# A change to a kernel

A Trainium2 kernel in raw Bass. Each change is traced through the code before it is run; then its result is given, and at the end why.

## The inputs

From the reference program:

~~~python
D_MODEL = 1024
BATCH = 1
SEQ = 256
DEPTH = 1
NSA_WIDTH = D_MODEL // 2
POOL_WIDTH = D_MODEL // 4
SGU_WIDTH = D_MODEL // 4
MIX_WIDTH = NSA_WIDTH + POOL_WIDTH + SGU_WIDTH
NSA_HEADS = 8
NSA_KV_GROUPS = 2
HEADS_PER_GROUP = NSA_HEADS // NSA_KV_GROUPS
HEAD_DIM = NSA_WIDTH // NSA_HEADS
KV_WIDTH = NSA_KV_GROUPS * HEAD_DIM
GATE_WIDTH = NSA_HEADS * 3
CMP_STRIDE = 16
CMP_LEN = 2 * CMP_STRIDE
CMP_HIDDEN = 2 * HEAD_DIM
SEL_BLOCK = 64
SEL_TOPK = 16
N_LOCAL_SEL = 2
SEL_RATIO = SEL_BLOCK // CMP_STRIDE
SEL_AGG = (1.0, 2.0, 2.0, 2.0, 1.0)
FORCE_SCORE = 1e9
WINDOW = 512
Q_BLOCK = 128
REL_BUCKETS = 32
REL_MAX_DIST = 1024
POOL_WINDOWS = (2, 4, 8, 16)
POOL_GROUPS = len(POOL_WINDOWS)
POOL_CH = POOL_WIDTH // POOL_GROUPS
SGU_GROUPS = 4
SGU_CH = SGU_WIDTH // SGU_GROUPS
SGU_CHUNK = 128
IN_WIDTHS = (NSA_WIDTH, KV_WIDTH, KV_WIDTH, KV_WIDTH, KV_WIDTH, KV_WIDTH, KV_WIDTH,
             GATE_WIDTH, POOL_WIDTH, SGU_WIDTH, SGU_WIDTH)
MEM_LEN = 256
def setup_inputs(seed=0):
    out = dict(first_inputs(seed))
    for name, value in second_inputs(seed + 1).items():
        if name != "x":
            out[name + "_2"] = value
    return out
def setup_inputs(seed=0):
    import zlib
    import numpy as np
    out = dict(_drawn_inputs(seed))
    spreads = {}
    factors = {'cmp_b1': 8.0,
     'cmp_b2': 8.0,
     'sgu_norm_b': 8.0,
     'conv_b': 6.794,
     'norm_mix_2': 5.807,
     'gdn_norm_2': 8.0,
     'dsa_q_norm_2': 8.0,
     'dsa_k_norm_2': 8.0,
     'conv_dw_b_2': 8.0,
     'conv_ln_g_2': 64.0,
     'conv_ln_b_2': 43.938,
     'norm_mem_2': 8.0,
     'norm_cross_2': 8.0,
     'xa_q_norm_2': 8.0,
     'xa_k_norm_2': 8.0,
     'norm_mlp_2': 15.185}
    for name, (base, spread) in spreads.items():
        noise = np.random.default_rng([zlib.crc32(name.encode()), seed]).standard_normal(out[name].shape)
        drawn = base * np.exp(spread * noise) if base else spread * noise
        out[name] = __import__('jax').numpy.asarray(drawn.astype(out[name].dtype))
    for name, factor in factors.items():
        out[name] = (out[name] * factor).astype(out[name].dtype)
    return out
~~~

## The kernel

This version passes the check below. Parts that the changes do not touch are left out, as marked.

~~~python
from contextlib import ExitStack
import numpy as np
import concourse.bass as bass
from concourse import mybir
F32 = mybir.dt.float32
F32R = mybir.dt.float32r
ALU = mybir.AluOpType
ACT = mybir.ActivationFunctionType
AX = mybir.AxisListType.X
P = 128
SEQ = 256
TT = SEQ // P
# ... lines 13 to 16 left out
HEADS = 8
GROUPS = 2
HG = HEADS // GROUPS
HEAD_ORDER = tuple(g * HG + i for i in range(HG) for g in range(GROUPS))
DK = 64
CMP_STRIDE = 16
CMP_LEN = 32
NCMP = SEQ // CMP_STRIDE - 1
# ... lines 25 to 51 left out
    at, out = 0, {}
# ... lines 53 to 56 left out
PAR, NPAR = columns([
    ("gains", 8 * KD), ("cmp_pos", 2 * CMP_PAIRS), ("cmp_b1", 2), ("cmp_w2", 128), ("cmp_b2k", 1),
    ("cmp_b2v", 128), ("relb", HEADS), ("pool_w", 128), ("pool_scale", 2), ("sgu_g", 256), ("sgu_b", 256),
# ... lines 60 to 72 left out
GAIN = {n: i for i, n in enumerate(["mix", "memkv", "mem", "ffn", "mix2", "mem2", "cross", "mlp"])}
def shape_constants():
# ... lines 75 to 79 left out
    row, col = i[:, None], i[None, :]
    same = row // CHUNK == col // CHUNK
# ... lines 82 to 96 left out
    for g, w in enumerate(POOL_WINDOWS):
# ... lines 98 to 123 left out
def plan():
    tiles = []
# ... lines 126 to 128 left out
    tiles.extend((n,) for n in ("q0", "q1", "bias_row", "kcvc", "kskw", "vsvw", "gates", "pool", "u", "v", "cmp_h", "cmp_kv"))
# ... lines 130 to 135 left out
    tiles.extend(("cmp_pT", t) for t in range(TT))
    tiles.extend(("pT", t, h) for h in range(HEADS) for t in range(TT))
# ... lines 138 to 145 left out
    tiles.extend((n,) for n in ("ug0", "ug1", "cq", "ck", "abw", "ab", "dq", "dqi", "dk"))
# ... lines 147 to 157 left out
    tiles.extend((n, t) for n in ("kA", "vA", "kk", "qk") for t in range(TT))
# ... lines 159 to 165 left out
    tiles.extend((n, t) for n in ("gu", "gw") for t in range(TT))
# ... lines 167 to 200 left out
def block_kernel(nc, a, out):
    ctx = ExitStack()
    with ctx:
# ... lines 204 to 225 left out
        accs = [ctx.enter_context(nc.psum_tensor(f"acc{b}", [P, 512], F32)) for b in range(4)]
        bias_rows_dram = nc.dram_tensor("bias_rows_scratch", [HEADS, DIST_COLS], F32, kind="Internal").ap()
# ... lines 228 to 231 left out
        def cut(at, *shape):
            n = int(np.prod(shape))
            assert at + n <= ARENA
            v = arena[:, at:at + n]
            if len(shape) == 1:
                return v
            names = "abcd"[:len(shape)]
            return v.rearrange(f"p ({' '.join(names)}) -> p {' '.join(names)}", **dict(zip(names, shape)))
# ... lines 240 to 250 left out
        tiles, units, fills = plan()
        TILE = {n: i for i, n in enumerate(tiles)}
        UNIT = {n: i for i, n in enumerate(units)}
        FILL = {n: i for i, n in enumerate(fills)}
        tile_full = sem("tile_full")
        tile_read = [sem(f"tile_read{b}") for b in range(NB)]
        acc_full = sem("acc_full")
# ... lines 258 to 264 left out
        def drained(name):
            return tile_read[TILE[name] % NB], TILE[name] // NB + 1
        def reader(name):
            return tile_read[TILE[name] % NB]
        def acc(name):
            return accs[FILL[name] % 4]
        def acc_filled(name):
            return acc_full, FILL[name] + 1
        def acc_drained(name):
            return acc_read, FILL[name] + 1
# ... lines 275 to 281 left out
        SPLIT = {u: i for i, u in enumerate(split_units)}
# ... lines 283 to 292 left out
        ACTS = {n: i for i, n in enumerate(act_parts)}
# ... lines 294 to 298 left out
        LOWS = {n: i for i, n in enumerate(n for n in act_parts if n not in low_drains)}
# ... lines 300 to 310 left out
            return slot_of(name).rearrange(
                f"p s ({' '.join(names)}) -> p s {' '.join(names)}", **dict(zip(names, shape)))
        def loaded(name):
            return unit_loaded[UNIT[name] % RING], 16 * (UNIT[name] // RING + 1)
        params_in = sem("params_in")
        consts_in = sem("consts_in")
        first_params_in = sem("first_params_in")
        first_consts_in = sem("first_consts_in")
        x_in = [sem(f"x_in{t}") for t in range(TT)]
        mem_in = sem("mem_in")
        hots_in = sem("hots_in")
        bias_rows_out = sem("bias_rows_out")
        bias_tile_in = sem("bias_tile_in")
        gain_in = sem("post_gain_in")
        shifted_in = sem("kv_shifted_in")
        squares = sem("squares_summed")
        rstd_ready = sem("rstd_ready")
        normed = sem("x_normed_ready")
        x_done = sem("x_updated")
        blocks_ready = sem("cmp_blocks_ready")
        scored = sem("scores_biased")
        neg_max = sem("neg_max_ready")
        exped = sem("exp_done")
        weighed = sem("probs_weighed")
        sgu_stat = sem("sgu_stats_ready")
        sgu_rstd = sem("sgu_rstd_ready")
        sgu_normed = sem("sgu_normed_ready")
        masked_ws = sem("sgu_weights_masked")
        pooled = sem("pool_diff_ready")
        cmp_biases = sem("cmp_bias_ready")
        dve_chain = sem("dve_chain")
        act_chain = sem("act_chain")
        pool_chain = sem("pool_chain")
        gated = sem("ffn_gated")
        gate_act = sem("ffn_gate_act")
        tap2 = sem("ffn_tap2")
        out_done = sem("out_done")
        heads_done = sem("heads_attended")
        across_sq = sem("across_squares_ready")
        across_done = sem("across_normed")
        row_squares = sem("row_squares_ready")
        row_roots = {tag: sem(f"row_roots_{tag}") for tag in ("l", "xk", "o")}
        scaled_o = sem("gdn_o_scaled")
        level_masked = sem("level_masked")
        first_invT = sem("first_invT_ready")
        xq_squares = sem("xq_squares_ready")
        mem2_in = sem("mem2_in")
        tap3 = sem("gdn_last_tap")
        silu_done = sem("gdn_silu_done")
        idx_sum = sem("index_scores_summed")
        idx_causal = sem("index_scores_causal")
        picked = sem("topk_picked")
        dmask_ready = sem("dsa_mask_ready")
        d_max = sem("dsa_neg_max")
        d_exp = sem("dsa_exp_done")
        d_weighed = sem("dsa_probs_weighed")
        softplus_ln = sem("softplus_ln_ready")
        decay_sum = sem("decay_summed")
        decay_exp = sem("decay_exps_ready")
        rows_ready = sem("gate_rows_ready")
        gamma_diff = sem("gamma_exponents")
        gamma_exp = sem("gamma_exp_done")
        gamma_ready = sem("gammas_masked")
        kb_ready = sem("kb_ready")
        qe_ready = sem("qe_ready")
        v_news = sem("v_new_ready")
        conv_out = sem("conv31_done")
        conv_out_low = sem("conv31_first_half_done")
        conv_sq_ready = sem("ln_squares_ready")
        conv_norm = sem("ln_normed")
        conv_mix = sem("conv_mix_ready")
        x_max = sem("cross_neg_max")
        x_weighed = sem("cross_probs_weighed")
        relu_sq = sem("mlp_squared")
        relu_high = sem("mlp_square_high")
        mix_tail = sem("mix_tail_ready")
        qT = cut(0, 4, SEQ)
        toeplitz = cut(1024, HEADS, SEQ)
# ... lines 389 to 395 stand in the diff
        cmp_kT = cut(6656, NCMP)
        cmp_v = cut(6672, P)
        gates = cut(6800, TT, HEADS, 3)
        cmp_bias = cut(6848, TT, HEADS, NCMP)
        cmp_p = cut(7088, TT, HEADS, 32)
        cmp_pT = cut(7600, GROUPS, SEQ)
        soft = cut(8112, TT, 3, HEADS, 4)
        bias_rows = cut(8304, 384)
        probs = [[cut(8704 + (2048 if t else 0) + h * (512 if t else 256), 2, P * (t + 1)) for h in range(HEADS)]
                 for t in range(TT)]
        uT = cut(14848, 2, SEQ)
        v_n = cut(15360, TT, SEQ)
        v_g = cut(15872, TT, SEQ)
        kmT = cut(16384, KD, SEQ)
        vm = cut(18432, TT, D)
        hots = cut(16384, DIST_COLS)
        pool_a = cut(17408, 2, 272)
        pool_b = cut(17952, 2, 272)
        pool_c = cut(18496, 2, 272)
        pool_s = cut(19040, 2, SEQ)
        pool_d = cut(19552, 2, SEQ)
        qmT = cut(0, KD, SEQ)
        mprobs = [cut(2048 + 1024 * t, MEM_HEADS, SEQ) for t in range(TT)]
        mprobsT = cut(24576, MEM_HEADS, TT, SEQ)
        msoft = small[:, 0:TT * 3 * MEM_HEADS].rearrange("p (t k h) -> p t k h", t=TT, k=3)
        conv = [cut(512 * i, 2, SEQ) for i in range(3)]
        act_g = [cut(1536 + 256 * i, SEQ) for i in range(2)]
        prod = [cut(2048 + 256 * i, SEQ) for i in range(2)]
        prod_s = [cut_split(16384 + 512 * i, 2, SEQ) for i in range(4)]
        at_rest = cut_split(4096, 2, KD, SEQ)
        act_s = {"mix": (cut_split(12800, KD, SEQ), cut_split(24576, KD, SEQ)),
                 "memkv": (cut_split(24576, KD, SEQ), cut_split(3072, KD, SEQ)),
                 "mix2": (cut_split(24576, KD, SEQ), cut_split(7168, KD, SEQ))}
        act_s.update({stage: (at_rest[:, 0], at_rest[:, 1]) for stage in
                      ("out", "mem", "wo", "ffn", "out2", "cross", "xwo", "mlp")})
        slot_of_unit, held_before, in_slot = {}, {}, {}
        phases = ((SPLIT_INPUTS, (None, 20480, 8704)), (("mk", "mv"), (None, 20480)),
                  (("out", "mq", "wo", "up", "down"), (None, 20480, 12288, 8192)),
                  (SPLIT_INPUTS_2 + ("qkv", "z"), (None, 20480)),
                  (("out2", "xq", "xwo", "m1", "m2"), (None, 12352, 20480, 8192)))
        for kinds, slots in phases:
            phase_units = [u for u in split_units if (u if isinstance(u, str) else u[0]) in kinds]
            for i, u in enumerate(phase_units):
                at = slots[i % len(slots)]
                slot_of_unit[u] = extra_slot.rearrange("p (s n) -> p s n", s=2) if at is None else cut_split(at, 2, 2048)
                overlapping = [v for v, where in in_slot.items() if where == at or None not in (where, at)
                               and abs(where - at) < 4096]
                held_before[u] = max(overlapping, key=split_units.index) if overlapping else None
                in_slot[u] = at
        def slot_of(name):
            return slot_of_unit[name]
        cqT = cut(0, 2, SEQ)
        ckvT = cut(512, SEQ)
        kidxT = cut(768, SEQ)
        dqT = cut(1024, 2, SEQ)
        dqiT = cut(1536, 2, SEQ)
        dkT = cut(2048, SEQ)
        dv = cut(19576, TT, DK)
        dsq = cut(2432, 2, SEQ)
        dsk = cut(2944, SEQ)
        w_idx = cut(3968, TT, 4)
        ab_cols = small[:, 0:TT * 8].rearrange("p (t n) -> p t n", t=TT)
        top8 = cut(3976, TT, 8)
        dsoft = cut(19704, TT, 2, DSA_HEADS)
        idx_score = [cut(4096 + 256 * t, P * (t + 1)) for t in range(TT)]
        dmask = [cut(4608 + 256 * t, P * (t + 1)) for t in range(TT)]
        relu_l = [[cut(5120 + 1024 * t + 512 * par, 2, P * (t + 1)) for par in range(2)] for t in range(TT)]
        dprobs = [cut(at, DSA_HEADS, P * (t + 1)) for t, at in enumerate((19720, 25600))]
        dprobsT = [cut(4096, 2, TT, SEQ), cut(20480, 2, TT, SEQ)]
        gate_s = cut(10240, 2, SEQ)
        y_pad = cut(10752, 2, CONV_TAPS - 1 + SEQ)
        conv_y = cut(11328, 2, SEQ)
        conv_sq = cut(11840, 2, SEQ)
        conv_term = [cut(9216 + SEQ * i, SEQ) for i in range(2)]
        qkv = cut(12352, 12, SEQ)
        zT = cut(16448, GDN_HEADS, SEQ)
        gate_rows = cut(15424, 4, SEQ)
        row_tmp = cut(17472, 2, SEQ)
# ... lines 474 to 499 left out
        ACROSS = {n: i for i, n in enumerate(chunk2)}
# ... lines 501 to 504 left out
        STATI = {n: i for i, n in enumerate(STATS)}
# ... lines 506 to 508 left out
        hT_free = {"mix": None, "memkv": full(("v",)), "mem": acc_filled(("mv", 3)), "ffn": full(("mq", 3))}
        hT_free.update({"mix2": full(("up", FFN_PAIRS - 1)), "mem2": full(("z", 1)), "cross": acc_filled(("xv", 1)),
# ... lines 511 to 522 left out
        for u in units:
# ... lines 524 to 526 left out
            if last_unit[product] == u:
                LAST_OF_UNIT[u] = acc_filled((product, 1 if product == "xv" else 3))
# ... lines 529 to 602 left out
        def _(pool):
# ... lines 604 to 623 left out
            pool.dma_start(bias_rows_dram[:, 0:384], bias_rows[0:HEADS, :]).then_inc(bias_rows_out, 16)
            pool.wait_ge(bias_rows_out, 16)
            pool.dma_start(toeplitz, bass.AP(tensor=bias_rows_dram.tensor, offset=bias_rows_dram.offset,
                                             ap=[[1, P], [DIST_COLS, HEADS], [1, SEQ]])).then_inc(bias_tile_in, 16)
# ... lines 628 to 636 left out
            for g, w in enumerate(POOL_WINDOWS):
                dst = spare[g]
                link(pool.tensor_tensor(dst[:, :, 16:272], src[:, :, 16:272], src[:, :, 16 - w // 2:272 - w // 2], ALU.add))
                half = slice(64 * (g % 2), 64 * (g % 2) + 64)
# ... lines 641 to 695 left out
            for level in range(LEVELS):
                if level == 1:
                    pool.wait_ge(*full(("do",)))
                elif level == 2:
# ... lines 700 to 708 left out
        def _(act):
# ... lines 710 to 714 left out
            def square(name, views):
                if STATI[name]:
                    act.wait_ge(squares, STATI[name])
                for j, v in enumerate(views):
# ... lines 719 to 749 left out
            for i in range(2):
                name = (f"q{i}",)
                drain(name, qT[:, 2 * i:2 * i + 2, :], halves(name), scale=DK ** -0.5).then_inc(reader(name), 1)
# ... lines 753 to 757 left out
            for g in range(GROUPS):
                src = kcvcT[DK * g:DK * g + DK]
                act.dma_start(pairs[0:DK, :, g, :], src).then_inc(shifted_in, 16)
                act.dma_start(pairs[DK:P, :, g, 0:SEQ - 1], src[:, :, 1:SEQ]).then_inc(shifted_in, 16)
# ... lines 762 to 764 left out
            drain(("vsvw",), values.rearrange("p j t d -> p t j d"),
# ... lines 766 to 783 left out
            for t in range(TT):
                for h in HEAD_ORDER:
                    n += 1
                    act.wait_ge(neg_max, n + t + 1)
                    if h == 0:
                        for hh in range(HEADS):
                            ins = act.activation(cmp_p[:, t, hh, 0:NCMP], cmp_p[:, t, hh, 0:NCMP], ACT.Exp,
# ... lines 791 to 801 left out
            for t in range(TT):
                for half in range(2):
                    f = ("mv", 2 * t + half)
                    act.wait_ge(*acc_filled(f))
                    act.activation(vm[:, t, 512 * half:512 * half + 512], acc(f)[:, :], ACT.Copy).then_inc(acc_read, 1)
# ... lines 807 to 811 left out
            for i in range(2):
                act.wait_ge(*acc_filled(("o", i)))
            act.wait_ge(mix_tail, 1)
            act.wait_ge(*drained(("pool_out",)))
            for c in MIX_ORDER:
                high_mix("out", c, mixT[:, 2 * c:2 * c + 2, :] if c >= 2 else
                         acc(("o", c))[:, :].rearrange("p (c t) -> p c t", c=2))
            high_parts(upto(("mq", 1)))
            def post_squares(product, stage):
                for t in range(TT):
                    act.wait_ge(*acc_filled((product, 2 * t + 1)))
                    square((stage, t), [acc((product, 2 * t + half))[:, :] for half in range(2)])
# ... lines 824 to 835 left out
            m = HEADS * TT + TT
# ... lines 837 to 1019 left out
            for t in range(TT):
                act.wait_ge(*acc_filled(("xv", t)))
                act.activation(xv[:, t, :], acc(("xv", t))[:, :], ACT.Copy).then_inc(acc_read, 1)
# ... lines 1023 to 1071 left out
        def _(dve):
# ... lines 1073 to 1083 left out
            def drain_norm(stage):
# ... lines 1085 to 1088 left out
                def low_rows(t, half):
                    high, low = act_s[stage]
                    at = slice(4 * half, 4 * half + 4), slice(P * t, P * t + P)
# ... lines 1092 to 1118 left out
            dve.tensor_copy(bias_rows[0:HEADS, :], bank(("bias_row",))[0:HEADS, 0:384]).then_inc(reader(("bias_row",)), 1)
# ... lines 1120 to 1122 left out
            for kv in range(2):
                for g in range(GROUPS):
                    v = pairs[:, kv, g, :].rearrange("p (c j e) -> p j c e", j=8, e=2)
                    for hi in range(2):
                        ins = dve.tensor_tensor(blocks[:, kv, 8 * hi:8 * hi + 8, g, :], v[:, :, hi:hi + NCMP, 0],
                                                pos[:, kv, 8 * hi:8 * hi + 8].unsqueeze(2).broadcast_to([P, 8, NCMP]), ALU.add)
# ... lines 1129 to 1141 left out
            name = ("cmp_kv",)
            dve.wait_ge(*full(name))
            dve.tensor_scalar(cmp_kT, bank(name)[:, 0:NCMP], parc("cmp_b2k"), None, ALU.add)
            for j in range(4):
                rows_j = slice(32 * j, 32 * j + NCMP)
                ins = dve.tensor_tensor(cmp_v[rows_j, :], bank(name)[rows_j, 64:64 + P], parc("cmp_b2v")[rows_j, :], ALU.add)
            ins.then_inc(reader(name), 1)
            scale_rows("memkv", lambda t: xn[:, t, :])
            dve.memset(cmp_bias[:, 0, :, :], MASKED).then_inc(cmp_biases, 1)
            dve.wait_ge(bias_tile_in, 16)
            dve.wait_ge(cmp_biases, 1)
            for t in range(TT):
                first = P * t + P - CMP_LEN
                n = first // CMP_STRIDE + 1
                dve.tensor_copy(cmp_bias[:, t, :, 0:n], toeplitz[:, :, 0:first + 1:CMP_STRIDE][:, :, ::-1]
                                ).then_inc(cmp_biases, 1)
            dve.wait_ge(cmp_biases, 3)
            for t in range(TT):
                if t == 0:
                    dve.memset(cmp_p.rearrange("p t h c -> p (t h c)"), 0.0).then_inc(scored, 1)
                    dve.wait_ge(scored, 1)
                for g in range(GROUPS):
                    name = ("cmp_s", t, g)
                    hs = slice(HG * g, HG * g + HG)
                    dve.wait_ge(*full(name))
                    dve.tensor_tensor(cmp_p[:, t, hs, 0:NCMP],
                                      bank(name)[:, 0:HG * NCMP].rearrange("p (h c) -> p h c", h=HG),
                                      cmp_bias[:, t, hs, :], ALU.add).then_inc(reader(name), 1)
                dve.wait_ge(*drained(name))
                link(dve.tensor_reduce(soft[:, t, 0, :, 0], cmp_p[:, t, :, 0:NCMP], AX, ALU.max))
                dve.tensor_scalar(soft[:, t, 0, :, 0], soft[:, t, 0, :, 0], MASKED / 2, -1.0, ALU.max, ALU.mult
                                  ).then_inc(neg_max, 1)
                for h in HEAD_ORDER:
                    name = ("s", t, h)
                    n = P * (t + 1)
                    dve.wait_ge(*full(name))
                    dve.tensor_tensor(probs[t][h], bank(name)[:, 0:2 * n].rearrange("p (j s) -> p j s", j=2),
                                      toeplitz[:, h, 0:n][:, ::-1].unsqueeze(1).broadcast_to([P, 2, n]), ALU.add
                                      ).then_inc(reader(name), 1)
                    dve.wait_ge(*drained(name))
                    dve.tensor_reduce(soft[:, t, 0, h, 1:3], probs[t][h], AX, ALU.max, negate=True).then_inc(neg_max, 1)
                low_parts(upto(("mk", 0)) + t)
            name = ("pool_out",)
            dve.wait_ge(*full(name))
            dve.tensor_tensor(mixT[:, 4:6, :], bank(name)[:, :].rearrange("p (c t) -> p c t", c=2),
                              parc("pool_scale").unsqueeze(2).broadcast_to([P, 2, SEQ]), ALU.mult).then_inc(reader(name), 1)
            name = ("sgu_out",)
            dve.wait_ge(*full(name))
            for c in range(2):
                ins = dve.tensor_tensor(mixT[:, 6 + c, :].rearrange("p (t i) -> p t i", t=TT),
                                        bank(name)[:, SEQ * c:SEQ * c + SEQ].rearrange("p (t i) -> p t i", t=TT),
                                        parc("sgu_bias")[:, P * c:P * c + P].unsqueeze(1).broadcast_to([P, TT, P]), ALU.add)
            ins.then_inc(reader(name), 1)
            dve.wait_ge(*drained(name))
            dve.wait_ge(*drained(("u",)))
            dve.tensor_tensor(mixT[:, 6:8, :], mixT[:, 6:8, :], uT, ALU.mult).then_inc(mix_tail, 1)
            drain_norm("memkv")
            low_parts(upto(("mk", 2)))
            for t in range(TT):
                dve.wait_ge(exped, (HEADS + 1) * (t + 1))
                den = soft[:, t, 1, :, 0:3]
                link(dve.tensor_scalar(den, den, 1.0, None, ALU.max))
                link(dve.reciprocal(den, den))
                link(dve.tensor_tensor(den, den, gates[:, t, :, :], ALU.mult))
                dve.tensor_tensor(cmp_p[:, t, :, 0:NCMP], cmp_p[:, t, :, 0:NCMP],
                                  den[:, :, 0:1].broadcast_to([P, HEADS, NCMP]), ALU.mult).then_inc(weighed, 1)
                for h in range(HEADS):
                    dve.tensor_tensor(probs[t][h], probs[t][h],
                                      den[:, h, 1:3].unsqueeze(2).broadcast_to([P, 2, P * (t + 1)]), ALU.mult
                                      ).then_inc(weighed, 1)
                    if h % 4 == 3:
                        low_parts(upto(("mk", 3)) + 2 * t + h // 4)
            low_parts(upto(("mv", 3)))
            for t in range(TT):
                name = ("cmp_pT", t)
                dve.wait_ge(*full(name))
                dve.tensor_copy(cmp_pT[:, :, P * t:P * t + P], bank(name)[:, 0:SEQ].rearrange("p (g t) -> p g t", g=GROUPS)
                                ).then_inc(reader(name), 1)
# ... lines 1220 to 1233 stand in the diff
                dve.wait_ge(gain_in, 16 * n_gain)
                for t in range(TT):
                    dve.wait_ge(rstd_ready, STATI[(stage, t)] + 1)
                    for half in range(2):
                        c = slice(512 * half, 512 * half + 512)
                        dve.scalar_tensor_tensor(out=xn[:, t, c], in0=acc((product, 2 * t + half))[:, :],
                                                 scalar=stat((stage, t)), in1=post_gain[:, c], op0=ALU.mult,
                                                 op1=ALU.mult).then_inc(acc_read, 1)
                    dve.wait_ge(*acc_drained((product, 2 * t + 1)))
                    dve.tensor_tensor(x[:, t, :], x[:, t, :], xn[:, t, :], ALU.add).then_inc(x_done, 1)
                    dve.wait_ge(x_done, 2 * (n_gain - 1) + t + 1)
            def low_mix(product, c, src):
                dve.wait_ge(*high_there(("mix", product, c)))
                high, low = act_s[product]
                return dve.tensor_tensor(low[:, 2 * c:2 * c + 2, :], src, high[:, 2 * c:2 * c + 2, :], ALU.subtract)
            for c in MIX_ORDER:
                low_mix("out", c, mixT[:, 2 * c:2 * c + 2, :] if c >= 2 else
                        acc(("o", c))[:, :].rearrange("p (c t) -> p c t", c=2)
                        ).then_inc(acts_low if c >= 2 else acc_read, 1)
            low_parts(upto(("mq", 1)))
            post_norm("out", "out_post", 1)
            scale_rows("mem", lambda t: x[:, t, :], upto(("mq", 2)))
            drain_norm("mem")
            low_parts(upto(("wo", 0)))
            for t in range(TT):
                for hp in range(2):
                    dve.wait_ge(*full(("ms", t, hp)))
                    dve.tensor_reduce(msoft[:, t, 0, 2 * hp:2 * hp + 2],
                                      bank(("ms", t, hp))[:, :].rearrange("p (h s) -> p h s", h=2), AX, ALU.max,
                                      negate=True).then_inc(neg_max, 1)
            for t in range(TT):
                for hp in range(2):
                    dve.wait_ge(*drained(("ms", t, hp)))
                    den = msoft[:, t, 1, 2 * hp:2 * hp + 2]
                    link(dve.reciprocal(den, den))
                    dve.tensor_tensor(mprobs[t][:, 2 * hp:2 * hp + 2, :], mprobs[t][:, 2 * hp:2 * hp + 2, :],
                                      den.unsqueeze(2).broadcast_to([P, 2, SEQ]), ALU.mult).then_inc(weighed, 1)
            for t in range(TT):
                for hp in range(2):
                    name = ("mpT", t, hp)
                    dve.wait_ge(*full(name))
                    dve.tensor_copy(mprobsT[:, 2 * hp:2 * hp + 2, :, P * t:P * t + P],
                                    bank(name)[:, :].rearrange("p (h s t) -> p h s t", h=2, s=TT)
                                    ).then_inc(reader(name), 1)
            low_parts(upto(("wo", 2)))
            for c in range(4):
                low_mix("wo", c, bank(("mo", c))[:, :].rearrange("p (c t) -> p c t", c=2)).then_inc(reader(("mo", c)), 1)
            low_parts(upto(("up", 1)))
            post_norm("wo", "wo_post", 2)
            scale_rows("ffn", lambda t: x[:, t, :], upto(("up", 2)))
            drain_norm("ffn")
            cw = parc("conv_w").rearrange("p (j g w) -> p j g w", g=2, w=3)
            def taps(j):
                name = ("up", j)
                dve.wait_ge(tap2, j + 1)
                for s in (1, 2):
                    for g in range(2):
                        c = conv[j % 3][:, g, s:SEQ]
                        ins = dve.scalar_tensor_tensor(out=c, in0=bank(name)[:, SEQ * g:SEQ * g + SEQ - s],
                                                       scalar=cw[:, j, g, 2 - s:3 - s], in1=c, op0=ALU.mult, op1=ALU.add)
                    if s == 1:
                        link(ins)
                ins.then_inc(reader(name), 1)
            def gate_times_value(j):
                dve.wait_ge(gate_act, j + 1)
                if j >= 4:
                    dve.wait_ge(unit_spent, SPENT[("down", (j - 4) // 2)])
                dve.tensor_tensor(prod_s[j % 4][:, 0, :], act_g[j % 2], conv[j % 3][:, 1, :], ALU.mult)
                link(dve.tensor_tensor(prod[j % 2], act_g[j % 2], conv[j % 3][:, 1, :], ALU.mult))
                dve.tensor_tensor(prod_s[j % 4][:, 1, :], prod[j % 2], prod_s[j % 4][:, 0, :], ALU.subtract
                                  ).then_inc(gated, 1)
            for j in range(FFN_PAIRS + 1):
                if j < FFN_PAIRS:
                    low_parts(min(upto(("up", j)) + ffn_ahead(j), last_down))
                    taps(j)
                    low_parts(min(before(("up", j + 1)) + ffn_ahead(j + 1), last_down))
                if j >= 1:
                    gate_times_value(j - 1)
# ... lines 1312 to 1530 left out
            for n in range(NCHUNK):
                t, r = n // 2, slice(CHUNK * (n % 2), CHUNK * (n % 2) + CHUNK)
# ... lines 1533 to 1571 left out
            def add_product(product):
                for t in range(TT):
                    for half in range(2):
                        f = (product, 2 * t + half)
                        c = slice(512 * half, 512 * half + 512)
                        dve.wait_ge(*acc_filled(f))
                        dve.tensor_tensor(x[:, t, c], acc(f)[:, :], x[:, t, c], ALU.add).then_inc(acc_read, 1)
# ... lines 1579 to 1623 left out
        def _(pe):
# ... lines 1625 to 1661 left out
            def split_matmul(out, lhs, rhs, start, stop):
                for n, (p, q) in enumerate(((0, 0), (0, 1), (1, 0))):
# ... lines 1664 to 1684 left out
            def split_product_unit(unit, first, last, lhs):
                pe.wait_ge(low_ready, SPLIT[unit] + 1)
                w = split_weights(unit, 2, D)
                for kk in range(2):
                    for t in range(TT):
                        for half in range(2):
                            ins = split_matmul(acc((unit[0], 2 * t + half))[:, :], lambda p: lhs(p, kk, t),
                                               lambda p: w[:, p, kk, 512 * half:512 * half + 512], first and kk == 0,
                                               last and kk == 1)
                            if last and kk == 1:
                                ins.then_inc(acc_full, 1)
                if not last:
                    ins.then_inc(unit_spent, 1)
            def split_product(name, order):
                open_product(name)
                for n, c in enumerate(order):
# ... lines 1701 to 1705 left out
            def open_product(product):
                if FILL[(product, 0)]:
                    pe.wait_ge(acc_read, FILL[(product, 0)])
# ... lines 1709 to 1718 left out
            pe.matmul(ps[0:HEADS, 0:384], relb, hots[0:REL_BUCKETS + 1, P:DIST_COLS], start=True, stop=True).then_inc(tile_full, 1)
# ... lines 1720 to 1729 left out
            split_tall(("v",), "v", "mix")
            ps = open_tile(("cmp_h",))
            pe.wait_ge(blocks_ready, 1)
            for kv, u in enumerate(("cmp_w1k", "cmp_w1v")):
                pe.wait_ge(*loaded(u))
                w = weights(u, CMP_PAIRS, P)
                for j in range(CMP_PAIRS):
                    ins = pe.matmul(ps[:, 32 * kv:32 * kv + 30], w[:, j, :],
                                    blocks[:, kv, j, :, :].rearrange("p g c -> p (g c)"),
                                    start=(j == 0), stop=(j == CMP_PAIRS - 1))
            ins.then_inc(tile_full, 1)
            ps = open_tile(("cmp_kv",))
            pe.wait_ge(*drained(("cmp_h",)))
            w2 = parc("cmp_w2").rearrange("p (v d) -> p v d", v=2)
            for g in range(GROUPS):
                pe.matmul(ps[DK * g:DK * g + DK, 0:NCMP], w2[:, 0, :], cmp_hT[:, 0, NCMP * g:NCMP * g + NCMP],
                          start=True, stop=True)
            for j in range(4):
                for g in range(GROUPS):
                    ins = pe.matmul(ps[32 * j:32 * j + NCMP, 64 + DK * g:64 + DK * g + DK],
                                    cmp_hT[:, 1, NCMP * g:NCMP * g + NCMP], w2[:, 1, :], start=True, stop=True)
            ins.then_inc(tile_full, 1)
            def head_rows(h):
                return slice(DK * (h // HG), DK * (h // HG) + DK)
            for u in ("q0", "q1", "kskw", "vsvw", "cmp_kv"):
                pe.wait_ge(*drained((u,)))
            for t in range(TT):
                for g in range(GROUPS):
                    ps = open_tile(("cmp_s", t, g))
                    for i in range(HG):
                        ins = pe.matmul(ps[:, NCMP * i:NCMP * i + NCMP], qT[head_rows(HG * g), i, P * t:P * t + P],
                                        cmp_kT[head_rows(HG * g), :], start=True, stop=True)
                    ins.then_inc(tile_full, 1)
                for h in HEAD_ORDER:
                    ps = open_tile(("s", t, h))
                    n = P * (t + 1)
                    pe.matmul(ps[:, 0:2 * n].rearrange("p (j s) -> p j s", j=2), qT[head_rows(h), h % HG, P * t:P * t + P],
                              keysT[head_rows(h), :, 0:n], start=True, stop=True).then_inc(tile_full, 1)
            ps = open_tile(("pool_out",))
            pe.wait_ge(pooled, 1)
            pw = parc("pool_w").rearrange("p (c d) -> p c d", c=2)
            for g in range(4):
                r = slice(64 * (g % 2), 64 * (g % 2) + 64)
                ins = pe.matmul(ps[r, SEQ * (g // 2):SEQ * (g // 2) + SEQ], pw[r, g // 2, :], pool_d[r, g // 2, :],
                                start=True, stop=True)
            ins.then_inc(tile_full, 1)
            ps = open_tile(("sgu_out",))
            pe.wait_ge(sgu_normed, TT)
            pe.wait_ge(masked_ws, 1)
            wsT = parc("sgu_wT").rearrange("p (h t) -> p h t", h=4)
            for h in range(4):
                for t in range(TT):
                    at = SEQ * (h // 2) + P * t
                    ins = pe.matmul(ps[64 * (h % 2):64 * (h % 2) + 64, at:at + P], v_n[:, t, 64 * h:64 * h + 64],
                                    wsT[:, h, :], start=True, stop=True)
            ins.then_inc(tile_full, 1)
            norm_T("memkv", 2)
            drained_norm("memkv")
            pair_of_chunks(("mk", 0), ("mk", 0))
            rows_split("memkv")
            for c in range(1, 4):
                split_pair(("mk", c), "memkv")
            open_product("mv")
            for i in range(4):
                split_product_unit(("mv", i), i == 0, i == 3,
                                   lambda p, kk, t: act_s["memkv"][p][:, 2 * i + kk, P * t:P * t + P])
            for t in range(TT):
                pe.wait_ge(weighed, 1 + t * (HEADS + 1))
                ps = open_tile(("cmp_pT", t))
                for g in range(GROUPS):
                    ins = pe.transpose(ps[:, P * g:P * g + P],
                                       cmp_p[:, t, HG * g:HG * g + HG, :].rearrange("p h c -> p (h c)"), ident)
                ins.then_inc(tile_full, 1)
            def probs_T(h):
                for t in range(TT):
                    pe.wait_ge(weighed, 1 + t * (HEADS + 1) + h + 1)
                    ps = open_tile(("pT", t, h))
                    for j in range(2):
                        for s in range(t + 1):
# ... lines 1809 to 1836 stand in the diff
            pair_of_chunks(("mq", 0), ("mq", 0))
            rows_split("mem")
            for c in range(1, 4):
                split_pair(("mq", c), "mem")
            for c in range(4):
                pe.wait_ge(*drained(("mk", c)))
                pe.wait_ge(*drained(("mq", c)))
            for t in range(TT):
                for hp in range(2):
                    ps = open_tile(("ms", t, hp))
                    for j in range(2):
                        h = 2 * hp + j
                        for dd in range(2):
                            ins = pe.matmul(ps[:, SEQ * j:SEQ * j + SEQ], qmT[:, 2 * h + dd, P * t:P * t + P],
                                            kmT[:, 2 * h + dd, :], start=(dd == 0), stop=(dd == 1))
                    ins.then_inc(tile_full, 1)
            for t in range(TT):
                for hp in range(2):
                    pe.wait_ge(weighed, TT * (HEADS + 1) + 2 * t + hp + 1)
                    ps = open_tile(("mpT", t, hp))
                    for j in range(2):
                        for s in range(TT):
                            at = P * (2 * j + s)
                            ins = pe.transpose(ps[:, at:at + P], mprobs[t][:, 2 * hp + j, P * s:P * s + P], ident)
                    ins.then_inc(tile_full, 1)
            pe.wait_ge(*acc_drained(("mv", 3)))
            for c in range(4):
                if c % 2 == 0:
                    for t in range(TT):
                        pe.wait_ge(*drained(("mpT", t, c // 2)))
                ps = open_tile(("mo", c))
                for dd in range(2):
                    for s in range(TT):
                        ins = pe.matmul(ps[:, SEQ * dd:SEQ * dd + SEQ], vm[:, s, SEQ * c + P * dd:SEQ * c + P * dd + P],
                                        mprobsT[:, c, s, :], start=(s == 0), stop=(s == TT - 1))
                ins.then_inc(tile_full, 1)
            split_product("wo", range(4))
            norm_T("ffn", 6)
            drained_norm("ffn")
            open_product("down")
            for j in range(FFN_PAIRS + DOWN_LAG):
                if j == 0:
                    pair_of_chunks(("up", 0), ("up", 0))
                    rows_split("ffn")
                elif j < FFN_PAIRS:
                    split_pair(("up", j), "ffn")
                if j >= DOWN_LAG and j % 2 == 1:
                    i = (j - DOWN_LAG) // 2
                    pe.wait_ge(gated, 2 * i + 2)
                    split_product_unit(("down", i), i == 0, i == FFN_PAIRS // 2 - 1,
                                       lambda p, kk, t: prod_s[(2 * i + kk) % 4][:, p, P * t:P * t + P])
            def across_sum(tag):
                pe.wait_ge(across_sq, ACROSS[tag] + 1)
                ps = open_tile(("across", tag))
                sq = chunk2[tag][1]
                if tag == "dk":
                    ins = pe.matmul(ps[:, 0:SEQ], conc("block_ones"), sq, start=True, stop=True)
                else:
                    ones = conc("block_ones") if tag == "dq" else conc("ones")
                    ins = pe.matmul(ps[:, :], ones, sq.rearrange("p c t -> p (c t)"), start=True, stop=True)
                ins.then_inc(tile_full, 1)
            norm_T("mix2", 8)
            drained_norm("mix2")
            pair_of_chunks(("ug0",), "ug0")
            rows_split("mix2")
            split_pair(("ug1",), "mix2", "ug1")
            split_pair(("cq",), "mix2", "cq")
            split_pair(("ck",), "mix2", "ck")
            ps = open_tile(("abw",))
            pe.wait_ge(*loaded("ab"))
            for t in range(TT):
                ins = tall(ps[:, 12 * t:12 * t + 12], weights("ab", KD, 12), 0, 12, t)
            ins.then_inc(tile_full, 1)
            ps = open_tile(("ab",))
            pe.wait_ge(*drained(("abw",)))
            for n in range(2):
                for t in range(TT):
                    at = SEQ * n + P * t
                    ins = pe.transpose(ps[0:4, at:at + P], ab_cols[:, t, 4 * n:4 * n + 4], ident)
# ... lines 1916 to 1929 left out
            pe.matmul(ps[0:DK, 0:SEQ], w_kvb[:, 0:DK], ckvT, start=True, stop=True)
            pe.matmul(ps[DK:P, 0:SEQ], w_kvb[:, 0:DK], ckvT, start=True, stop=True)
            for t in range(TT):
                ins = pe.matmul(ps[:, SEQ + DK * t:SEQ + DK * t + DK], ckvT[:, P * t:P * t + P], w_kvb[:, DK:P],
# ... lines 1934 to 1938 left out
            for t in range(TT):
                for par in range(2):
# ... lines 1941 to 1943 left out
                    r = slice(DK * par, DK * par + DK)
# ... lines 1945 to 1980 left out
            for t in range(TT):
                for par in range(2):
                    ps = open_tile(("dl", t, par))
                    n = P * (t + 1)
                    r = slice(DK * par, DK * par + DK)
# ... lines 1986 to 2047 left out
            for j in range(2):
                for par in range(2):
                    o = ps[DK * par:DK * par + DK, SEQ * j:SEQ * j + SEQ]
# ... lines 2051 to 2055 left out
            pe.wait_ge(acc_read, FILL[("xv", 0)])
            value_steps = [(i, kk, t) for i in range(2) for kk in range(4) for t in range(TT)]
            def cross_values(n):
                for i, kk, t in value_steps[:n]:
                    if kk == 0 and t == 0:
                        pe.wait_ge(*loaded(("xv", i)))
                    ins = pe.matmul(acc(("xv", t))[:, :], hT[:, 4 * i + kk, P * t:P * t + P],
                                    weights(("xv", i), 4, 512)[:, kk, :], start=(i == 0 and kk == 0),
                                    stop=(i == 1 and kk == 3))
                    if i == 1 and kk == 3:
                        ins.then_inc(acc_full, 1)
                    elif kk == 3 and t == 1:
# ... lines 2068 to 2099 left out
            for n in range(NCHUNK):
                t, lo = n // 2, CHUNK * (n % 2)
                r = slice(lo, lo + CHUNK)
# ... lines 2103 to 2179 left out
            for j in range(MLP_UNITS + MLP_LAG):
# ... lines 2181 to 2183 left out
                elif j < MLP_UNITS:
# ... lines 2185 to 2202 left out
def small_parameters(i):
    def a(name):
        return np.asarray(i[name])
    both = {}
# ... lines 2207 to 2214 left out
    both["relb"] = np.concatenate([a("rel_bias"), np.full((1, HEADS), MASKED, np.float32)], 0)
# ... lines 2216 to 2240 left out
def kernel(**inputs):
# ... lines 2242 to 2245 left out
    q = w_in[:, :512].reshape(D, GROUPS, HG, DK).transpose(0, 2, 1, 3).reshape(D, 512)
    kv = w_in[:, 768:1280].reshape(D, 2, 2, GROUPS * DK).transpose(0, 2, 1, 3).reshape(D, 512)
# ... lines 2248 to 2250 left out
    arrays = {
        "x": i["x"][0], "mem": i["mem"][0], "params": small_parameters(i), "consts": shape_constants(),
        "hots": bucket_one_hots(), "w_in": np.concatenate([q, w_in[:, 512:768], kv, w_in[:, 1280:]], 1), "cmp_w1": i["cmp_w1"][0].reshape(2, CMP_LEN * DK, P),
# ... lines 2254 to 2269 left out
~~~

## The check

Each version is built for the chip and then run in the instruction-level simulator with its race detector on. The run must end, and the outputs must be finite and agree with the reference within bounds. A version can fail by a data race, a semaphore race, a deadlock, NaN or inf, wrong values, a read of memory that it has not written, or a refusal by the build. The simulator fills memory that was never written with NaN and refuses most reads of bytes that still belong to an earlier tile. The race detector takes semaphore waits and drains, with what follows from them, as order. Queue order serves between TensorE's matmuls and transposes, except in the row-tile case below; on another engine it does not order a compute instruction's write after an earlier compute instruction's read, whatever the distance. It also counts as data races, when nothing orders them, two engines on one PSUM bank and 32-partition quadrant, reads included; two matmuls from different row tiles of one tiling mode into one bank and quadrant; and two Pool instructions in which different Q7 cores both read or both write the same 16 partitions, the cores being counted from each operand's start partition. A wait on an engine's compute instruction covers its earlier compute instructions. Most reads of SBUF or PSUM bytes last written under another tensor's name are refused, padding included.

## Change 1, to the kernel above

~~~diff
--- before.py
+++ after.py
@@ -389,7 +389,7 @@
         pairs = cut(3072, 2, GROUPS, SEQ)
         blocks = cut(4096, 2, CMP_PAIRS, GROUPS, NCMP)
         kcvcT = cut(5056, 2, SEQ)
-        probsT = [cut(3072 + 1024 * i, 2, TT, SEQ) for i in range(2)]
+        probsT = [cut(1024 + 1024 * i, 2, TT, SEQ) for i in range(4)]
         keysT = cut(5568, 2, SEQ)
         values = cut(6080, 2, TT, P)
         cmp_hT = cut(6592, 2, 32)
@@ -1220,14 +1220,15 @@
             for h in range(HEADS):
                 if h in (2, 5):
                     low_parts(upto(("out", MIX_ORDER[int(h == 5)])))
-                if h >= 2:
-                    k = h - 2
-                    dve.wait_ge(*(acc_filled(("o", k // 4)) if k % 4 == 3 else (heads_done, k - k // 4 + 1)))
+                if h == 4:
+                    dve.wait_ge(heads_done, 1)
+                elif h == 6:
+                    dve.wait_ge(*acc_filled(("o", 0)))
                 for t in range(TT):
                     name = ("pT", t, h)
                     n = t + 1
                     dve.wait_ge(*full(name))
-                    dve.tensor_copy(probsT[h % 2][:, :, 0:n, P * t:P * t + P],
+                    dve.tensor_copy(probsT[h % 4][:, :, 0:n, P * t:P * t + P],
                                     bank(name)[:, 0:SEQ * n].rearrange("p (j s t) -> p j s t", j=2, s=n)
                                     ).then_inc(reader(name), 1)
             def post_norm(product, stage, n_gain):
@@ -1809,28 +1810,35 @@
                             at = P * (j * (t + 1) + s)
                             ins = pe.transpose(ps[:, at:at + P], probs[t][h][:, j, P * s:P * s + P], ident)
                     ins.then_inc(tile_full, 1)
-            def attend(h):
-                g, c = h // HG, h // 2
+            def attend(c):
                 f = ("o", c // 2)
-                if h % 4 == 0 and FILL[f] >= 4:
+                if c % 2 == 0 and FILL[f] >= 4:
                     pe.wait_ge(acc_read, FILL[f] - 3)
-                if h == 0:
+                if c == 0:
                     for t in range(TT):
                         pe.wait_ge(*drained(("cmp_pT", t)))
-                for t in range(TT):
-                    pe.wait_ge(*drained(("pT", t, h)))
-                o = acc(f)[DK * (h % 2):DK * (h % 2) + DK, SEQ * (c % 2):SEQ * (c % 2) + SEQ]
-                pT = probsT[h % 2]
+                pair = (2 * c, 2 * c + 1)
+                for h in pair:
+                    for t in range(TT):
+                        pe.wait_ge(*drained(("pT", t, h)))
+                g = pair[0] // HG
+                o = [acc(f)[DK * i:DK * i + DK, SEQ * (c % 2):SEQ * (c % 2) + SEQ] for i in range(2)]
+                vg = slice(DK * g, DK * g + DK)
                 for j in range(2):
-                    pe.matmul(o, values[:, j, 0, DK * g:DK * g + DK], pT[:, j, 0, :], start=(j == 0), stop=False)
-                    pe.matmul(o[:, P:SEQ], values[:, j, 1, DK * g:DK * g + DK], pT[:, j, 1, P:SEQ], start=False, stop=False)
-                r = slice(32 * (h % HG), 32 * (h % HG) + NCMP)
-                return pe.matmul(o, cmp_v[r, DK * g:DK * g + DK], cmp_pT[r, g, :], start=False, stop=True)
-            for h in range(HEADS + 1):
-                if h < HEADS:
-                    probs_T(h)
-                if h >= 1:
-                    attend(h - 1).then_inc(acc_full if (h - 1) % 4 == 3 else heads_done, 1)
+                    for i, h in enumerate(pair):
+                        pe.matmul(o[i], values[:, j, 0, vg], probsT[h % 4][:, j, 0, :], start=(j == 0), stop=False)
+                    for i, h in enumerate(pair):
+                        pe.matmul(o[i][:, P:SEQ], values[:, j, 1, vg], probsT[h % 4][:, j, 1, P:SEQ], start=False, stop=False)
+                for i, h in enumerate(pair):
+                    r = slice(32 * (h % HG), 32 * (h % HG) + NCMP)
+                    ins = pe.matmul(o[i], cmp_v[r, vg], cmp_pT[r, g, :], start=False, stop=True)
+                return ins
+            for c in range(HEADS // 2 + 1):
+                if c < HEADS // 2:
+                    probs_T(2 * c)
+                    probs_T(2 * c + 1)
+                if c >= 1:
+                    attend(c - 1).then_inc(acc_full if (c - 1) % 2 == 1 else heads_done, 1)
             split_product("out", MIX_ORDER)
             norm_T("mem", 4)
             drained_norm("mem")
~~~

### Trace

1. The diff, hunk by hunk.
 - Hunk 1: `probsT` goes from two buffers at columns 3072 and 4096 to four at 1024, 2048, 3072 and 4096. Each is 2*2*256 = 1024 columns, so they span 1024 to 5120.
 - Hunk 2: the DVE waits before the `probsT` copies change from one per head for `h >= 2` to `heads_done` at h = 4 and `acc_filled(("o", 0))` at h = 6. The index becomes `h % 4`.
 - Hunk 3: `attend` takes a head pair c and interleaves its two heads. The PE loop has five trips instead of nine, and `heads_done` rises twice instead of six times.

2. Overlaps of the new places. `toeplitz` is 1024..3072, under buffers 0 and 1. `pairs` is 3072..4096 and `blocks` 4096..5056. `kcvcT` starts at 5056, so its first 64 columns lie under buffer 3. The memkv low half, `cut_split(3072, KD, SEQ)`, is 3072..5120. Buffers 2 and 3 sit where the two old buffers sat, so the new bytes are 1024..3072. No growth, and no bound is passed.

3. Are all reads of `toeplitz` finished before h = 0 writes column 1024? Queue order on DVE does not order a write after a read. The two `cmp_bias` copies increment `cmp_biases`, and `dve.wait_ge(cmp_biases, 3)` follows. Each score add reads `toeplitz[:, h, 0:n]`, increments `reader(name)`, and the next line is `dve.wait_ge(*drained(name))`, the last for ("s", 1, 7). The DMA that fills `toeplitz` is covered by `bias_tile_in`. All the printed readers are on DVE and waited for.

4. Is the memkv low half still being read when h = 2 writes 3072? PE reads it in the `mk` and `mv` matmuls, issued before the `cmp_pT` and `pT` transposes. DVE waits `full(name)` for those transposes, and a wait on a PE instruction covers its earlier ones. Closed by `dve.wait_ge(*full(name))`.

5. Who later writes these bytes? `qmT` is 0..2048, now over buffer 0; `mprobs` is 2048..4096, over buffers 1 and 2; `at_rest` starts at 4096, over buffer 3. ACT waits `acc_filled(("o", i))` for both i before `high_mix("out", ...)`, which covers every attend matmul. The `mq` drains and the `ms` exponentials follow PE work issued after those attends. `mixT` and some other buffers are placed in left-out lines; nothing printed puts them in 1024..3072.

6. Reuse of the four buffers. h = 0..3 write fresh places. At h = 4 `heads_done` 1 means attend(0) is over, so buffers 0 and 1 are free for h = 4 and 5. At h = 6 `acc_filled(("o", 0))` means attend(1) is over, so buffers 2 and 3 are free for h = 6 and 7. In the other direction attend waits `drained(("pT", t, h))` for both heads and both t. The second `heads_done` increment is also PE's and later; it cannot stand in for the first.

7. Is every byte read from `probsT` written? For t = 0 the copy writes s = 0, columns 0..127; for t = 1 it writes s = 0 and 1, columns 128..255. Attend reads s = 0 whole and s = 1 only at `P:SEQ`. The unwritten corner, s = 1 columns 0..127, is never read.

8. Can the loop stall? PE order: pT of heads 0,1; 2,3; attend(0); 4,5; attend(1); 6,7; attend(2); attend(3). DVE drains heads 0 to 3 without waiting for attend, so the first four transposes and attend(0) go through. Draining heads 4 and 5 needs attend(0), issued before their transposes; draining 6 and 7 needs attend(1), issued before theirs. However few tile banks there are, no cycle arises. The plan's `pT` order, h outer and t inner, agrees with `probs_T(2 * c)`, `probs_T(2 * c + 1)`.

9. Counts. `acc_full` rises at c = 1 and c = 3, once per `("o", ...)` fill as before. `FILL[f]` is waited for at c = 0 and c = 2, before the first matmul into each bank. Other uses of `heads_done` in left-out lines cannot be seen.

10. Accumulation bits. The pair's groups are open together in one bank, head 2c in partitions 0..63 and head 2c+1 in 64..127. The Trainium skill's PSUM page says `first_mm` clears bits over the bank in the quadrants written, and that groups in different quadrants of one bank are independent. Head 2c's start clears quadrants 0 and 1; head 2c+1's clears 2 and 3. Each start covers all 256 columns before the partial `P:SEQ` matmul. For c = 1 the start also clears the bits of columns 0..255, whose groups are finished; data stays.

11. Row tiles. The compressed matmul takes `r = slice(32 * (h % HG), ...)`, 15 rows, so heads 0, 1, 2, 3 use row tiles 0, 32, 64, 96. Heads 0 and 1 write different quadrants. Heads 0 and 2 write the same bank and quadrants 0 and 1 from row tiles 0 and 64, and heads 1 and 3 likewise in quadrants 2 and 3. Before the change, DVE at h = 2 waited for head 0, and `drained(("pT", t, 2))` carried that to PE. That wait is gone: DVE at h = 2 and 3 waits for no attend. With four tile banks, which the eight PSUM banks less four accumulators allow, `probs_T(5)` asks only for the drains of head 3. No semaphore orders head 0's compressed matmul before head 2's.

12. Does other order stand between them? After attend(0) come the full 128-row transposes for heads 4 and 5, then the 128-row `values` matmuls of head 2 into the same bank and quadrants, then its compressed matmul. Each neighbouring step is between a 32-row tile and the whole array, which are not two row tiles of one tiling mode, so queue order serves for each. Chained, head 0's small matmul precedes the full-row ones and these precede head 2's. The TensorE page also gives matmul start and end as program order. The remaining question is whether the detector follows that chain or asks for a semaphore between the two small matmuls. Heads 4 with 6 and 5 with 7 raise it again. On the stated rule the chain holds, though narrowly.

13. Operands. Shapes and start partitions are those of the old matmuls; the copy is still a PSUM-to-SBUF `tensor_copy` of fp32. Nothing new to refuse.

14. Weighing. Storage, waits, counts and accumulation close. The riskiest new access is buffer 0 over `toeplitz`, closed by `dve.wait_ge(*drained(name))` after each score add. The main doubt is step 11, where a strict pairwise row-tile test would report a PSUM race first. The forecast is a pass, with a data race as the alternative.

Verdict before the run: it passes the check (chance of passing: 62 in 100).

### Result

The version failed with a data race.

~~~text
PsumBankConflict: PSUM bank conflict (core 0): PE WRITE(acc0) and the earlier PE WRITE(acc0) both use PSUM bank 4, partitions 0-31, and nothing orders them: the earlier instruction is PE instruction #780 and engine PE is only synchronized with PE instructions through #771. PSUM collision: two Tensor Engine matmuls from different row tiles (stationary operands at SBUF partitions 0 and 64, tiling mode 32x64) write the same PSUM bank quadrant (partitions 0-63 and 0-63) without ordering. The PE array runs different row tiles of one tiling mode concurrently; on trn2 this is NRT error 1004 (PSUM_COLLISION) at 4 or more fp32 columns per matmul and silently wrong sums at 1-2 columns.
Prior Instruction I-4059 :  PE Matmult out=[dt.float32@acc0_set:[[512, 64], [1, 256]]] in=[dt.float32@arena_set+7600:[[26624, 15], [1, 256]], dt.float32@arena_set+6672:[[26624, 15], [1, 64]]] start_tensor_calc=False stop_tensor_calc=True tile_size=(32, 64) tile_position=(0, 0) 
Current Instruction I-4093 :  PE Matmult out=[dt.float32@acc0_set+256:[[512, 64], [1, 256]]] in=[dt.float32@arena_set+1711536:[[26624, 15], [1, 256]], dt.float32@arena_set+1710608:[[26624, 15], [1, 64]]] start_tensor_calc=False stop_tensor_calc=True tile_size=(32, 64) tile_position=(64, 0) 
~~~

## Trying a fix

Step 11 found it: #780 is head 0's compressed matmul (column 7600, partition 0); I-4093 is head 2's (1711536 = 64 * 26624 + 7600). PE is synchronized only through #771. A semaphore wait must order the pairs, heads 4/6 and 5/7 included; PE's own `heads_done` supplies it.

~~~diff
--- before.py
+++ after.py
@@ -1830,4 +1830,6 @@
                     for i, h in enumerate(pair):
                         pe.matmul(o[i][:, P:SEQ], values[:, j, 1, vg], probsT[h % 4][:, j, 1, P:SEQ], start=False, stop=False)
+                if c % 2 == 1:
+                    pe.wait_ge(heads_done, c // 2 + 1)
                 for i, h in enumerate(pair):
                     r = slice(32 * (h % HG), 32 * (h % HG) + NCMP)
~~~

At c = 1 and c = 3 PE waits for 1 and 2, raised by the last compressed matmul of attend(0) and attend(2); each covers both heads of its pair. The producers are issued earlier, so no stall arises, and the second increment follows the first wait on PE. Heads within a pair write different quadrants. The remaining risk is a storage race hidden behind this one, in the new columns 1024..3072 through left-out lines. Chance of passing: 88 in 100.

The patched version passed the check.

The pass confirms that the missing order was the fault; the patched version was not run on a chip. The wait cures it: PE holds the second pair's compressed matmuls in each bank until the first pair's are complete. Interleaved pairs, four buffers and the shorter loop stay. The wait at c = 3 was not tested alone, and the failing run stopped before that pair.

## Why change 1 failed

The stated check lets queue order serve TensorE except across row tiles of one tiling mode in one bank and quadrant, so a semaphore wait or a drain must order the two. The passing kernel had one: DVE's `heads_done` wait before head 2's copies, carried to PE by `drained(("pT", t, 2))`. On the chip, the PSUM page gives error 1004 for such collisions. Full-height matmuls lie between these two, and the TensorE page has matmuls start and complete in program order, so whether they would overlap is unclear.

The trace in hindsight. Step 12 went wrong. Step 11 had the exact pair and the missing wait: "No semaphore orders head 0's compressed matmul before head 2's." Step 12 then claimed order by chaining: "Chained, head 0's small matmul precedes the full-row ones and these precede head 2's." The stated rule makes its exception for the two instructions compared, and the run shows that full-height matmuls between them do not serve as a link. What does count was in the code: the old wait for an earlier attend at every `h >= 2` (`heads_done`, or `acc_filled` at h = 5), which the change removed for heads 2 and 3.

Step 12's likeness for heads 4 with 6 holds in the printed code: at h = 6 DVE waits only `acc_filled(("o", 0))`, which ends with head 3. Step 9's counts hold, and step 11 did ask what order the removed waits had carried. Step 14's "Storage, waits, counts and accumulation close" fails on the waits, since it rests on step 12's chain.

To carry over. When a change drops or delays a semaphore wait around matmuls that use different row tiles of one tiling mode and one PSUM bank and quadrant, look for a path of semaphore waits or drains between each such pair, and do not count intervening full-height matmuls as that path.
